# A change to a kernel

A Trainium2 kernel in raw Bass for eight cores. Each change is traced through the code before it is run; then its result is given, and at the end why.

## The inputs

From the reference program:

~~~python
D_MODEL = 2048
BATCH = 8
SEQ = 2048
DEPTH = 1
HEAD_DIM = 64
MIX_WIDTH = D_MODEL
DIFF_WIDTH = MIX_WIDTH // 2
DIFF_HEADS = DIFF_WIDTH // (2 * HEAD_DIM)
SWA_WIDTH = MIX_WIDTH - DIFF_WIDTH
SWA_Q_HEADS = SWA_WIDTH // HEAD_DIM
SWA_KV_HEADS = SWA_Q_HEADS // 4
SWA_GROUP = SWA_Q_HEADS // SWA_KV_HEADS
WINDOW = 128
Q_BLOCK = 128
D_FF = -(-8 * D_MODEL // (3 * 256)) * 256
RMS_EPS = 1e-5
DIFF_Q_COLS = DIFF_HEADS * 2 * HEAD_DIM
DIFF_K_COLS = DIFF_HEADS * 2 * HEAD_DIM
DIFF_V_COLS = DIFF_HEADS * 2 * HEAD_DIM
SWA_Q_COLS = SWA_Q_HEADS * HEAD_DIM
SWA_K_COLS = SWA_KV_HEADS * HEAD_DIM
SWA_V_COLS = SWA_KV_HEADS * HEAD_DIM
IN_COLS = DIFF_Q_COLS + DIFF_K_COLS + DIFF_V_COLS + SWA_Q_COLS + SWA_K_COLS + SWA_V_COLS
def setup_inputs(seed: int = 0) -> dict:
    key = jax.random.key(seed)
    ks = jax.random.split(key, 16)
    f32 = jnp.float32
    nrm = lambda k, shape, s: jax.random.normal(k, shape, f32) * s
    return {
        "x": nrm(ks[0], (BATCH, SEQ, D_MODEL), 1.0),
        "attn_norm_w": 1.0 + nrm(ks[1], (DEPTH, D_MODEL), 0.02),
        "w_in": nrm(ks[2], (DEPTH, D_MODEL, IN_COLS), D_MODEL ** -0.5),
        "lambda_q1": nrm(ks[3], (DEPTH, HEAD_DIM), 0.1),
        "lambda_k1": nrm(ks[4], (DEPTH, HEAD_DIM), 0.1),
        "lambda_q2": nrm(ks[5], (DEPTH, HEAD_DIM), 0.1),
        "lambda_k2": nrm(ks[6], (DEPTH, HEAD_DIM), 0.1),
        "subln_w": 1.0 + nrm(ks[7], (DEPTH, 2 * HEAD_DIM), 0.02),
        "sinks": nrm(ks[8], (DEPTH, SWA_Q_HEADS), 0.5),
        "w_out": nrm(ks[9], (DEPTH, MIX_WIDTH, D_MODEL), MIX_WIDTH ** -0.5),
        "ffn_norm_w": 1.0 + nrm(ks[10], (DEPTH, D_MODEL), 0.02),
        "w_gate": nrm(ks[11], (DEPTH, D_MODEL, D_FF), D_MODEL ** -0.5),
        "w_up": nrm(ks[12], (DEPTH, D_MODEL, D_FF), D_MODEL ** -0.5),
        "w_down": nrm(ks[13], (DEPTH, D_FF, D_MODEL), D_FF ** -0.5),
        "final_norm_w": 1.0 + nrm(ks[14], (D_MODEL,), 0.02),
    }
~~~

## The kernel

This version passes the check below. Parts that the changes do not touch are left out, as marked.

~~~python
import math
from dataclasses import dataclass, field
import numpy as np
import concourse.bass as bass
import concourse.mybir as mybir
from concourse.bass_utils import run_bass_kernel_spmd
F32 = mybir.dt.float32
BF16 = mybir.dt.bfloat16
AF = mybir.ActivationFunctionType
ALU = mybir.AluOpType
AX = mybir.AxisListType
S = 2048
D = 2048
NK = 16
GT = 512
EPS = 1e-5
LAMBDA_INIT = 0.8 - 0.6 * math.exp(-0.3 * 0)
SLOPE_D = [2.0 ** (-8.0 * (h + 1) / 8) for h in range(8)]
SLOPE_S = [2.0 ** (-8.0 * (h + 1) / 16) for h in range(16)]
NSLOT = 5
# ... lines 21 to 26 stand in the diff
VBUF = [0, 0, 1, 1, 0, 0] + [1] * 8 + [0, 0]
VSET = {4: 2, 6: 4, 14: 3}
def heads_of(u):
# ... lines 30 to 32 left out
def qk_columns():
    cols = [np.arange(128) + h * 128 for h in range(8)]
# ... lines 35 to 41 left out
def v_columns():
    cols = [np.concatenate([np.arange(128) + 2048 + h * 128 for h in (a, a - 1)]) for a in (7, 5, 3, 1)]
# ... lines 44 to 52 left out
class Dense:
    kind: str
    a: int
    tg: int
    pieces: list
    unit: int = 0
    count: int = 16
    cost: float = 1.0
# ... lines 61 to 66 stand in the diff
    job: int
    mms: list
    exps: list
    blocks: list
    masks: list
# ... lines 72 to 114 left out
class Plan:
    def __init__(self):
        self.steps = []
        self.groups = []
        self.items = []
        self.jobs = []
        self.pieces = []
        self.piece_last = []
        self.slot = []
        self.slot_turn = []
        self.empty = {"q": 0, "k": 0, "v": 0, "x2": 0, "g": 0, "u": 0}
        self.banks = list(range(8))
        self.turn = 0
        self.rest = []
# ... lines 129 to 131 left out
    def step(self, *s):
        self.steps.append(s)
    def bank(self):
        b = self.banks[self.turn % len(self.banks)]
        self.turn += 1
        return b
    def piece(self, *p):
        self.pieces.append(p)
        self.piece_last.append(-1)
        r = len(self.pieces) - 1
        slot = r if r <= NSLOT else (r - 1) % NSLOT
        self.slot.append(slot)
        self.slot_turn.append(self.slot[:r].count(slot) + 1)
        return r
    def follower(self, r):
        return None if r == NSLOT else r + NSLOT + (1 if r < NSLOT else 0)
    def begin(self, grp):
        n = len(self.groups)
        self.groups.append(grp)
        grp.bank = self.bank()
        grp.first = any(self.piece_last[r] < 0 for r in grp.pieces)
        kind = {"o": "x2", "d": "x2"}.get(grp.kind, grp.kind)
        self.empty[kind] += 1
        grp.seq = self.empty[kind]
        for r in grp.pieces:
            self.piece_last[r] = n
        return n
# ... lines 159 to 174 left out
    def whole(self, grp, empty=True):
        n = self.begin(grp)
        self.step("mm", n, 0, grp.count)
        if empty:
            self.step("ev", n)
        self.release(n)
        return n
    def release(self, n):
        for r in self.groups[n].pieces:
            if r in self.final and self.final[r] == id(self.groups[n]):
                if self.follower(r) is not None:
                    self.step("ld", self.follower(r))
    def stretch(self, groups):
        assert not self.rest
        self.rest = groups
        for grp in groups:
            for r in grp.pieces:
                self.final[r] = id(grp)
    def fill(self, cost):
        self.owed += cost
        while self.rest and self.owed >= 0.5:
            grp = self.rest[0]
            if self.done == 0:
                self.current = self.begin(grp)
                self.turned = 0
            k = min(grp.count - self.done, max(1, int(self.owed / grp.cost + 0.5)))
            ripe = [t for t in self.transposes if t[0] > 0]
            if ripe and self.turned < 2:
                at = grp.count * (2 + self.turned) // 4
                if self.done < at:
                    k = min(k, at - self.done)
                else:
                    self.transposes.remove(ripe[0])
                    self.step("tr", ripe[0][1], self.other_bank(grp.bank))
                    self.turned += 1
            self.step("mm", self.current, self.done, self.done + k)
            self.owed -= k * grp.cost
            self.done += k
            if self.done == grp.count:
                self.rest.pop(0)
                self.done = 0
                self.step("ev", self.current)
                self.release(self.current)
                self.after_group()
    def other_bank(self, b):
        return self.bank() if len(self.banks) > 2 else 1 - b
    def all_transposes(self):
        for t in self.transposes:
            self.step("tr", t[1], self.bank())
        self.transposes = []
# ... lines 225 to 227 left out
    def flush(self):
        self.fill(1e6)
        self.owed = 0.0
# ... lines 231 to 287 left out
        for _ in range(3):
            self.fill(3)
            self.later()
    def build(self):
        self.final = {}
        self.owed = 0.0
        self.due = []
# ... lines 295 to 297 left out
        self.banks, self.turn = [0, 1], 0
# ... lines 299 to 305 left out
        kept = self.rest[-2:]
        self.rest = self.rest[:-2]
        self.run_jobs([(nu - 2, g) for g in range(4)] + [(nu - 1, 0), (nu - 1, 1)], 6)
        self.flush()
        self.rest = kept
# ... lines 311 to 317 left out
    def opening(self):
# ... lines 319 to 322 left out
        waiting = []
        for tg in range(4):
            gq, gk = Dense("q", UNITS[0][1], tg, [q]), Dense("k", 8 + UNITS[0][1], tg, [k])
            gv = [Dense("v", a, 2 * tg + i, v[a], 2 * a, count=32, cost=0.5) for a in range(2) for i in range(2)]
            if tg == 3:
                for grp in (gq, gk, gv[1], gv[3]):
# ... lines 329 to 352 stand in the diff
        while self.due:
            self.later()
# ... lines 355 to 388 stand in the diff
    def outproj_b(self):
# ... lines 390 to 396 stand in the diff
            self.fill(16)
            self.square_last()
            if n in (1, 2):
                self.step("S", 4 + n - 1, self.bank())
            if n in (3, 4):
                self.step("B", 4 + n - 3, self.bank())
            for _ in range(2):
                if n >= 4 and h2 and (h2[0][0] == 0 or n >= 5):
                    self.step("h2", *h2.pop(0))
            if n >= 3:
                self.step("xl", n + 5)
        self.sums_out()
        assert not h2
    def ffn(self, half):
# ... lines 411 to 417 stand in the diff
                self.step("rl", j)
        count = 0
        for t, (f0, f1) in enumerate(THIRDS):
            for f in range(f0, f1):
                for kind in ("g", "u"):
                    r = self.piece("w" + kind, f)
                    self.final[r] = 0
                    pair = [Dense(kind, f, tg, [r]) for tg in tgs]
                    self.final[r] = id(pair[1])
                    for grp in pair:
# ... lines 428 to 433 left out
                        if count > 6 and h2:
                            self.step("h2", *h2.pop(0))
                            if len(h2) >= 3:
                                self.step("rl", 32 - len(h2) + 2)
                        if count > 6 and fo:
# ... lines 439 to 473 stand in the diff
    plan = Plan()
    steps, groups, items, jobs, pieces = plan.steps, plan.groups, plan.items, plan.jobs, plan.pieces
    def din(name, shape):
        return nc.dram_tensor(name, shape, F32, kind="ExternalInput").ap()
    xT = din("xT", [D, S])
# ... lines 479 to 483 left out
    wd = din("wd", [16, 128, 44 * 128])
# ... lines 485 to 497 left out
    X2 = at("X2", [128, NK, 1024], F32, at_a)
    stage = [at(f"stage{i}", [128, NK, GT], F32, at_b + i * 32768) for i in range(2)]
    OB = at("OB", [128, NK, S], BF16, at_b)
# ... lines 501 to 508 left out
    sq_in = at("sq_in", [128, 3, GT], F32, at_c + 33280)
    acc_in = [at(f"acc_in{i}", [128, GT], F32, at_c + 39424 + i * 2048) for i in range(2)]
    sqr = at("sqr", [128, 2, GT], F32, at_c)
    sg = at("sg", [128, 2, GT], F32, at_c + 4096)
    act = at("act", [128, 15, 1024], BF16, at_c + 8192)
    XS = at("XS", [128, 8, GT], F32, at_c + 16384)
    RS = at("RS", [128, 3, GT], F32, at_c + 39424)
    rbc = at("rbc", [128, 4, GT], F32, at_e)
# ... lines 517 to 519 left out
    def const(name, shape, dt):
        n = 2 if dt == BF16 else 4
        for q in shape[1:]:
            n *= q
        t = at(name, shape, dt, place["at"])
        place["at"] += (n + 31) // 32 * 32
        return t
# ... lines 527 to 535 left out
    nw = par[:, 0:48].rearrange("p (a k) -> p a k", a=3)
    sinkbc = par[:, 48:64]
    sublnbc = par[:, 64:192]
    lam4 = par[:, 192:448].rearrange("p (a e) -> p a e", a=4)
    ones = const("ones", [128, 4], F32)
# ... lines 541 to 548 stand in the diff
    vq = const("vq", [128, 4], F32)
    rq = const("rq", [128, 4], F32)
    den = const("den", [128, 2, 4], F32)
    rden = const("rden", [128, 2, 4], F32)
    assert place["at"] <= 16481 + 212863, place["at"]
    ps = nc.alloc_psum_tensor("ps", [128, 8, GT], F32)
    def sem(name):
        return nc.alloc_semaphore(name)
    s_set_pool, s_set_dve, s_set_act = sem("s_set_pool"), sem("s_set_dve"), sem("s_set_act")
# ... lines 558 to 563 stand in the diff
    s_rl = [sem(f"s_rl{i}") for i in range(3)]
    s_st = [sem(f"s_st{d}") for d in range(NK)]
    s_sl = sem("s_sl")
    s_dg = sem("s_dg")
    s_qk = sem("s_qk")
    s_pv = sem("s_pv")
    s_tr = sem("s_tr")
    s_S, s_B = sem("s_S"), sem("s_B")
    s_sq = sem("s_sq")
    s_rb = sem("s_rb")
    s_vev = sem("s_vev")
# ... lines 575 to 586 left out
    s_x2 = sem("s_x2")
# ... lines 588 to 590 left out
    s_rs = sem("s_rs")
    s_rq = sem("s_rq")
    s_von = sem("s_von")
    exp_end, mk_end, diff_seq = [], [], {}
    ne = nm = 0
    for it in items:
        e = []
        for m in range(2):
            ne += len(it.exps)
            e.append(ne)
        exp_end.append(e)
        nm += 1 if it.masks else 0
        mk_end.append(nm)
# ... lines 604 to 610 stand in the diff
    for s in steps:
        if s[0] == "ev":
            grp = groups[s[1]]
            kind = {"k": "q", "d": "o"}.get(grp.kind, grp.kind)
            seq[kind] += 1
            grp.seq = seq[kind]
# ... lines 617 to 623 stand in the diff
    for i, it in enumerate(items):
        for (kt, q, col) in it.blocks:
# ... lines 626 to 636 left out
        return Vs[:, kt, 2 * u[1] + m, :]
    def pv_place(n, m, q):
# ... lines 639 to 646 stand in the diff
        s = plan.slot[r]
        return wr[:, s, :] if s < NSLOT else wx[:]
    def pe_program():
        freed = [None] * 8
        st = {"tr": 0, "x2": 0, "glu": 0, "third": -1}
        def take(b, sem_, value):
            if freed[b] is not None:
                PE.wait_ge(*freed[b])
            freed[b] = (sem_, value)
        def inputs(n, grp, i):
            if grp.kind == "q" and grp.unit == 0:
                PE.wait_ge(s_hT, grp.tg * 16 + i + 1)
            if grp.kind == "o" and i == 0 and grp.a == 0 and grp.tg % 2 == 0:
                PE.wait_ge(s_oT, st["tr"])
            if grp.kind == "g" and i == 0 and grp.a == 0:
                PE.wait_ge(s_h2, 16 * (grp.tg + 1) if grp.tg < 2 else 64)
            if grp.kind == "d" and i == 0 and st["third"] != (grp.tg // 2, grp.k0):
                PE.wait_ge(s_glu, st["glu"] - 2)
            if grp.kind == "d" and i == grp.count - 1 and st["third"] != (grp.tg // 2, grp.k0):
                PE.wait_ge(s_glu, st["glu"])
                st["third"] = (grp.tg // 2, grp.k0)
        def dense(n, a, b):
# ... lines 669 to 680 stand in the diff
                    ins = PE.matmul(out=ps[:, grp.bank, j * 256:(j + 1) * 256], lhsT=hT[:, k, t:t + 128],
                                    rhs=w[:, k % 8 * 256:(k % 8 + 1) * 256], start=(i == 0), stop=(k == 15),
                                    skip_group_check=True)
# ... lines 684 to 691 stand in the diff
                st["glu"] += 1
        def scores(i):
            it = items[i]
            n, g, first, last = jobs[it.job]
            u = UNITS[n]
            if it.first:
                PE.wait_ge(s_qke, max(qk_ready["q", q_row(u), g], qk_ready["k", k_row(u), g]))
            for m in range(2):
                take(score_bank(i, m), s_exp, exp_end[i][m])
            for x, (kt, q0, nq, col) in enumerate(it.mms):
                for m in range(2):
                    r = slice(m * 64, (m + 1) * 64)
                    c = (4 * g + q0) * 128
                    ins = PE.matmul(out=ps[:, score_bank(i, m), col:col + nq * 128],
# ... lines 706 to 709 left out
        def values(i):
            it = items[i]
            n, g, first, last = jobs[it.job]
# ... lines 713 to 724 left out
            for x, (kt, q, col) in enumerate(it.blocks):
                for m in range(2):
# ... lines 727 to 729 left out
                    ins = PE.matmul(out=ps[:, b, c:c + w], lhsT=pT[:, i % 3, m, col:col + 128], rhs=v,
# ... lines 731 to 733 left out
        def transposes(j, b):
# ... lines 735 to 737 left out
            if UNITS[n][0] == "d":
                PE.wait_ge(s_obf, diff_seq[j])
            else:
                PE.wait_ge(s_fr, j + 1)
            tp = ps[:, b, 0:256].bitcast(BF16)
            for q in range(4):
# ... lines 744 to 760 stand in the diff
            ins.then_inc(s_B, 1)
        PE.wait_ge(s_set_pool, 12)
        PE.wait_ge(s_von, 2)
        for s in steps:
            if s[0] == "mm":
# ... lines 766 to 776 left out
    def act_program():
        st = {"e": 0, "ring": 0, "tr": 0}
        def exps(i):
# ... lines 780 to 784 left out
            for m in range(2):
                ACT.wait_ge(s_qk, 2 * i + m + 1)
                for (col, nc_, b) in it.exps:
                    ACT.activation(out=pT[:, i % 3, m, col:col + nc_], in_=ps[:, score_bank(i, m), col:col + nc_],
                                   func=AF.Exp, scale=0.125, bias=bias[:, b[m]:b[m] + 1]).then_inc(s_exp, 1)
# ... lines 790 to 804 stand in the diff
            if grp.kind == "v":
                ACT.wait_ge(s_dg, n + 1)
                if grp.a < 2:
                    ACT.wait_ge(s_rs, grp.tg // 2 + 1)
                for j in range(2):
                    t = 2 * grp.tg + j
                    src = ps[:, grp.bank, j * 256:(j + 1) * 256]
                    if grp.a < 4:
                        dst, src = Vd[VBUF[grp.unit]][:, t, :, 0:128], src.rearrange("p (h e) -> p h e", h=2)
                    else:
                        dst, src = Vs[:, t, :, 0:64], src.rearrange("p (h e) -> p h e", h=4)
                    ins = ACT.activation(out=dst, in_=src, func=AF.Copy, scale=rst[:, t // 4, t % 4:t % 4 + 1])
# ... lines 817 to 823 left out
        def output(j, b):
            n, g, first, last = jobs[j]
# ... lines 826 to 836 left out
        for s in steps:
            if s[0] == "x":
                for k in range(8 * s[2], 8 * s[2] + 8):
                    if k % 4 == 0:
                        ACT.wait_ge(s_x[s[1] % 2][k // 4], 16 * (s[1] // 2 + 1))
# ... lines 842 to 844 left out
            elif s[0] == "qk":
                exps(s[1])
            elif s[0] == "ev":
                empty(s[1])
# ... lines 849 to 858 stand in the diff
                if sid in (4, 5):
                    ACT.wait_ge(s_qke, 104)
                elif sid in (6, 7):
                    ACT.wait_ge(s_h2, 32)
                elif sid in (8, 9):
# ... lines 864 to 870 stand in the diff
        sq_at = {}
        def chained(ins):
            ins.then_inc(s_dch, 1)
            st["dch"] += 1
        def add_square(sid, k):
            DVE.wait_ge(s_sq, sq_at[sid, k])
# ... lines 877 to 884 stand in the diff
            for k in range(8 * half, 8 * half + 8):
                if k % 4 == 0:
                    DVE.wait_ge(s_x[tg % 2][k // 4], 16 * (tg // 2 + 1))
                DVE.tensor_scalar(out=hT[:, k, tg * GT:(tg + 1) * GT], in0=stage[tg % 2][:, k, :],
                                  scalar1=nw[:, 0, k:k + 1], scalar2=None, op0=ALU.mult).then_inc(s_hT, 1)
                st["sq"] += 1
                sq_at[tg, k] = st["sq"]
                if k >= 2:
                    add_square(tg, k - 1)
            if half:
                add_square(tg, NK - 1)
        def empty(n):
# ... lines 897 to 903 stand in the diff
                DVE.wait_ge(s_dg, n + 1)
                dst = Qb[grp.unit % 2] if grp.kind == "q" else Kb[KBUF[grp.unit]]
                DVE.tensor_tensor(out=dst[:, grp.tg * GT:(grp.tg + 1) * GT], in0=src, in1=rbc[:, grp.tg, :],
                                  op=ALU.mult).then_inc(s_qke, 1)
            elif grp.kind == "u":
# ... lines 909 to 911 left out
                DVE.wait_ge(s_sil, grp.seq)
                DVE.wait_ge(s_dg, n + 1)
                f = grp.a - THIRDS[grp.a // 15][0]
                DVE.tensor_tensor(out=act[:, f, grp.tg % 2 * GT:(grp.tg % 2 + 1) * GT],
                                  in0=sg[:, (grp.seq - 1) % 2, :], in1=src, op=ALU.mult).then_inc(s_glu, 1)
            else:
                if grp.kind == "o" and grp.tg >= 2:
                    j = 2 * grp.a + grp.tg - 2
# ... lines 920 to 926 stand in the diff
                    else:
                        DVE.wait_ge(s_xa[grp.a], 16 if grp.tg < 2 else 32)
                    st["x2"][grp.tg, grp.a] = grp.seq
                DVE.wait_ge(s_dg, n + 1)
                DVE.tensor_tensor(out=dst, in0=src, in1=dst, op=ALU.add).then_inc(s_x2, 1)
        def mask(i):
            it = items[i]
            DVE.wait_ge(s_exp, exp_end[i][1])
            for x, (col, nb, which) in enumerate(it.masks):
                tile = (maskC if which == "C" else maskP)[:]
                for m in range(2 if nb > 1 else 1):
                    if nb > 1:
                        blk = pT[:, i % 3, m, col:col + nb * 128].rearrange("p (q e) -> p q e", e=128)
                        ins = DVE.tensor_tensor(out=blk, in0=blk, in1=tile.unsqueeze(1).broadcast_to([128, nb, 128]),
                                                op=ALU.mult)
                    else:
                        blk = pT[:, i % 3, :, col:col + 128]
                        ins = DVE.tensor_tensor(out=blk, in0=blk, in1=tile.unsqueeze(1).broadcast_to([128, 2, 128]),
# ... lines 945 to 974 left out
        def window_output(j, u, last):
# ... lines 976 to 985 left out
            for m in range(2):
                ins = DVE.tensor_tensor(out=obf[:, j % NOBF, :, m * 64:(m + 1) * 64], in0=o[m][:, :, 0:64],
                                        in1=rden[:, m, :].unsqueeze(2).broadcast_to([128, 4, 64]), op=ALU.mult)
            ins.then_inc(s_fr, 1)
        def normalised(j):
# ... lines 991 to 993 left out
            for q in range(4):
                ins = DVE.scalar_tensor_tensor(out=obf[:, j % NOBF, q, :], in0=ost[:, q, :], scalar=rq[:, q:q + 1],
                                               in1=sublnbc, op0=ALU.mult, op1=ALU.mult)
            ins.then_inc(s_obf, 1)
        def ffn_input(tg, k):
            if tg < 2:
                if k == 0:
                    DVE.wait_ge(s_rb, 4 + tg + 1)
                    DVE.wait_ge(s_x2, 32)
                src = tile_of(tg, k)
            else:
                j = 2 * k + tg - 2
                if j == 0:
                    DVE.wait_ge(s_rb, 8)
                DVE.wait_ge(s_rl[j % 3], 16 * (j // 3 + 1))
# ... lines 1009 to 1020 stand in the diff
            DVE.tensor_tensor(out=lam4[:, 0, :], in0=lam4[:, 0, :], in1=lam4[:, 1, :], op=ALU.mult).then_inc(s_set_dve, 1)
            DVE.tensor_tensor(out=lam4[:, 2, :], in0=lam4[:, 2, :], in1=lam4[:, 3, :], op=ALU.mult).then_inc(s_set_dve, 1)
# ... lines 1023 to 1026 left out
            for h in range(7, 1, -1):
                b = BIAS_AT["g", h, -3]
                DVE.tensor_scalar(out=bias[:, b:b + 16], in0=Tg[:], scalar1=SLOPE_D[h], scalar2=None,
                                  op0=ALU.mult).then_inc(s_set_dve, 1)
# ... lines 1031 to 1048 left out
        for s in steps:
# ... lines 1050 to 1052 left out
                    constants()
            elif s[0] == "ev":
                empty(s[1])
# ... lines 1056 to 1062 stand in the diff
            elif s[0] == "f1":
                n, g, first, last = jobs[s[1]]
                if UNITS[n][0] == "d":
                    diff_output(s[1], last)
                else:
                    window_output(s[1], UNITS[n], last)
            elif s[0] == "f1b":
                if s[1] in diff_seq:
                    head_squares(s[1])
            elif s[0] == "f2":
# ... lines 1073 to 1084 stand in the diff
                final(*s[1:])
    def pool_program():
        st = {"set": 0}
        def made(ins):
            ins.then_inc(s_set_pool, 1)
            st["set"] += 1
        def selected(tile, op, fill, base_, pattern, cm):
            POOL.wait_ge(s_set_pool, st["set"])
            made(POOL.affine_select(out=tile[:], in_=tile[:], compare_op=op, fill=fill, base=base_, pattern=pattern,
                                    channel_multiplier=cm))
        def source(name, a, *more):
# ... lines 1096 to 1099 left out
            if name == "wd":
                f0, f1 = THIRDS[more[0]]
                return wd[a][:, f0 * 128:f1 * 128], (f1 - f0) * 128
            return {"wo": wo, "wg": wg, "wu": wu}[name][a], 2048
        def load(r):
            if r >= len(pieces):
                return
            if r > NSLOT:
# ... lines 1108 to 1116 stand in the diff
        selected(identf, ALU.not_equal, 1.0, 0, [[-1, 128]], 1)
        made(POOL.memset(ones[:], 1.0))
        made(POOL.memset(nh[:], -0.5))
        made(POOL.memset(maskC[:], 1.0))
        selected(maskC, ALU.is_ge, 0.0, 0, [[1, 128]], -1)
        made(POOL.memset(maskP[:], 1.0))
        selected(maskP, ALU.is_ge, 0.0, -1, [[-1, 128]], 1)
        made(POOL.iota(Tg[:], pattern=[[-128, 16]], base=128, channel_multiplier=1,
                       allow_small_or_imprecise_dtypes=True))
        made(POOL.iota(Td[:], pattern=[[-128, 5]], base=-64, channel_multiplier=1,
# ... lines 1127 to 1132 stand in the diff
            if s[0] == "ld" and s[1] > NSLOT:
# ... lines 1134 to 1140 stand in the diff
                    POOL.wait_ge(s_vq, diff_seq[j])
                    POOL.tensor_tensor(out=rq[:], in0=vq[:], in1=nh[:], op=ALU.pow).then_inc(s_rq, 1)
                if j == first4:
                    POOL.wait_ge(s_pv, last3 + 1)
                    POOL.memset(Vs[:, :, :, 64:66], 1.0).then_inc(s_von, 1)
    def sp_program():
# ... lines 1147 to 1152 stand in the diff
            for q in range(4):
                SP.dma_start(out=stage[tg % 2][:, 4 * q:4 * q + 4, :],
                             in_=xT_k[:, 4 * q:4 * q + 4, tg * GT:(tg + 1) * GT]).then_inc(s_x[tg % 2][q], 16)
        def second_half_x(j):
            d, tg = j // 2, 2 + j % 2
            if j >= 8:
                SP.wait_ge(s_xt[j % 8], 16 * (j // 8))
                SP.wait_ge(s_sq, sq_at[(j - 8) // 2, 2 + j % 2])
            SP.dma_start(out=XS[:, j % 8, :],
                         in_=xT[d * 128:(d + 1) * 128, tg * GT:(tg + 1) * GT]).then_inc(s_xl[j % 8], 16)
        SP.dma_start(out=par[:], in_=params).then_inc(s_par, 16)
        x_load(0)
        for tg in range(1, 4):
            x_load(tg)
        for s in steps:
            if s[0] == "xa":
                SP.wait_ge(s_dg, 144)
                for d in range(NK):
                    SP.dma_start(out=X2[:, d, :], in_=xT[d * 128:(d + 1) * 128, 0:1024]).then_inc(s_xa[d], 16)
            elif s[0] == "xb":
                SP.wait_ge(s_pv, len(items))
                for j in range(8):
                    second_half_x(j)
            elif s[0] == "xl":
# ... lines 1177 to 1188 stand in the diff
                SP.wait_ge(s_xt[j % 8], 16 * (j // 8 + 1))
                if j < 3:
                    SP.wait_ge(s_tr, 64)
                else:
# ... lines 1193 to 1203 stand in the diff
                SP.dma_start(out=X2[:, d, :].rearrange("p (t n) -> p t n", t=2),
# ... lines 1205 to 1211 stand in the diff
    pool_program()
    sp_program()
    return nc
# ... lines 1215 to 1240 left out
~~~

## The check

Each version is built for the chip and then run in the instruction-level simulator with its race detector on. The run must end, and the outputs must be finite and agree with the reference within bounds. A version can fail by a data race, a semaphore race, a deadlock, NaN or inf, wrong values, a read of memory that it has not written, or a refusal by the build. The simulator fills memory that was never written with NaN and refuses most reads of bytes that still belong to an earlier tile.

## Change 1, to the kernel above

~~~diff
--- before.py
+++ after.py
@@ -21,6 +21,8 @@
 NOBF = 3
 LAG = 2
 THIRDS = [(0, 15), (15, 30), (30, 44)]
+SPANS = [(t, 0, GT) for _ in range(2) for t in range(4)] + [(0, 0, GT), (1, 0, GT), (2, 0, GT), (3, 0, 256), (3, 256, GT)]
+NSPAN = len(SPANS)
 UNITS = ([("d", h) for h in range(7, 1, -1)] + [("w", c, i) for c in range(2) for i in range(4)]
          + [("d", 1), ("d", 0)])
 KBUF = [0, 1, 0, 1, 0, 1] + [0] * 4 + [1] * 4 + [0, 1]
@@ -61,6 +63,8 @@
     first: bool = False
     k0: int = 0
     bank: int = 0
+    cols: tuple = (0, GT)
+    sid: int = -1
     seq: int = 0
 @dataclass
 class Item:
@@ -329,24 +333,25 @@
                     for r in grp.pieces:
                         self.final[r] = id(grp)
             self.step("x", tg, 0)
-            for n in waiting:
+            for n in waiting[:2]:
                 self.step("ev", n)
             self.step("x", tg, 1)
-            waiting = [self.begin(gq), self.begin(gk)]
+            for n in waiting[2:]:
+                self.step("ev", n)
             if tg == 0:
+                waiting = [self.begin(gq), self.begin(gk)]
                 for i in range(NK):
                     for n in waiting:
                         self.step("mm", n, i, i + 1)
                 self.step("S", tg, self.bank())
+                waiting.append(self.whole(gv[0], False))
+                self.step("B", tg, self.bank())
+                waiting += [self.whole(x, False) for x in gv[1:]]
             else:
-                self.step("mm", waiting[0], 0, NK)
-                self.release(waiting[0])
                 self.step("S", tg, self.bank())
-                self.step("mm", waiting[1], 0, NK)
-                self.release(waiting[1])
-            waiting.append(self.whole(gv[0], False))
-            self.step("B", tg, self.bank())
-            waiting += [self.whole(x, False) for x in gv[1:]]
+                waiting = [self.whole(gq, False)]
+                self.step("B", tg, self.bank())
+                waiting += [self.whole(x, False) for x in [gk] + gv]
         for n in waiting:
             self.step("ev", n)
     def outproj_a(self, nu):
@@ -355,34 +360,33 @@
         groups = []
         for d in range(NK):
             r = self.piece("wo", d)
-            groups += [Dense("o", d, tg, [r]) for tg in range(2)]
-        head, tail = groups[:12], groups[12:]
+            groups += [Dense("o", d, tg, [r], sid=4 + tg) for tg in range(2)]
         for grp in groups:
             for r in grp.pieces:
                 self.final[r] = id(grp)
         self.hooks = [self.square_last]
         self.sums = []
-        self.rest = head
+        self.rest = groups[:12]
         self.all_transposes()
         self.run_jobs([(nu - 1, 3)], 12)
         self.drain()
         self.flush()
-        while self.due:
+        self.banks = list(range(8))
+        self.rest = groups[12:]
+        for _ in range(3):
+            self.fill(8)
             self.later()
-        self.all_transposes()
+        self.flush()
         self.step("xb")
-        self.banks = list(range(8))
-        self.rest = tail
-        self.flush()
         self.sums_out()
         self.hooks = []
+        assert not self.transposes and not self.due
     def square_last(self):
         grp = self.groups[-1]
-        which = 2 if grp.kind == "d" else 1
-        self.step("sq", which, grp.tg, grp.a)
+        self.step("sq", grp.sid, grp.a)
         self.sums_out()
         if grp.a:
-            self.sums.append((which, grp.tg, grp.a))
+            self.sums.append((grp.sid, grp.a))
     def sums_out(self):
         while self.sums:
             self.step("ac", *self.sums.pop(0))
@@ -390,7 +394,7 @@
         groups = []
         for d in range(NK):
             r = self.piece("wo", d)
-            groups += [Dense("o", d, tg, [r]) for tg in (2, 3)]
+            groups += [Dense("o", d, tg, [r], sid=4 + tg) for tg in (2, 3)]
         self.stretch(groups)
         h2 = [(tg, k) for tg in (0, 1) for k in range(NK)]
         for n in range(32):
@@ -411,7 +415,7 @@
         tgs = (2 * half, 2 * half + 1)
         n = 0
         h2 = [(tg, k) for k in range(NK) for tg in (2, 3)] if half == 0 else []
-        fo = [(0, d, tg) for d in range(NK) for tg in (0, 1)] if half == 1 else []
+        fo = [(8 + tg, d) for d in range(NK) for tg in (0, 1)] if half == 1 else []
         sid = 6 if half == 0 else 8
         for j in range(3):
             if half == 0:
@@ -439,35 +443,46 @@
                             self.step("fo", *fo.pop(0))
                             if len(fo) % 2 == 0:
                                 self.step("xr", 15 - len(fo) // 2)
-            last = half == 1 and t == 2
-            order = [(d, tg) for d in range(NK) for tg in tgs]
-            if last:
-                order = [(d, tg) for tg in tgs for d in range(NK)]
+                    if half == 1 and t == 2 and f % 2:
+                        self.step("lw", (f - f0) // 2)
             self.sums = []
-            fb = [(1, d, 2) for d in range(NK)]
-            r = -1
-            for i, (d, tg) in enumerate(order):
-                if last or i % 2 == 0:
-                    r = self.piece("wd", d, t)
-                grp = Dense("d", d, tg, [r], count=f1 - f0, k0=t)
-                self.final[r] = id(grp) if last or i % 2 else 0
-                self.whole(grp)
-                if t == 2:
-                    self.square_last()
-                if last and i == 17:
-                    self.step("S", 10, self.bank())
-                if last and i == 19:
-                    self.step("B", 10, self.bank())
-                if last and i > 20:
-                    for _ in range(2):
-                        if fb:
-                            self.step("fo", *fb.pop(0))
+            if half == 1 and t == 2:
+                self.last_third()
+                break
+            for d in range(NK):
+                r = self.piece("wd", d, t)
+                pair = [Dense("d", d, tg, [r], count=f1 - f0, k0=t, sid=8 + tg) for tg in tgs]
+                self.final[r] = id(pair[1])
+                for grp in pair:
+                    self.whole(grp)
+                    if t == 2:
+                        self.square_last()
             self.sums_out()
-        if half == 1:
-            self.step("S", 11, self.bank())
-            self.step("B", 11, self.bank())
+    def last_third(self):
+        for d in range(7, NK):
+            self.step("lw", d)
+        fo = []
+        for sid in range(10, NSPAN):
+            tg, c0, c1 = SPANS[sid]
             for d in range(NK):
-                self.step("fo", 1, d, 3)
+                self.whole(Dense("d", d, tg, [], count=14, k0=2, cols=(c0, c1), sid=sid))
+                self.square_last()
+                if sid > 10 and d == 1:
+                    self.step("S", sid - 1, self.bank())
+                if sid > 10 and d == 3:
+                    self.step("B", sid - 1, self.bank())
+                    fo += [(sid - 1, x) for x in range(NK)]
+                if fo:
+                    self.step("fo", *fo.pop(0))
+                if fo and sid == 12:
+                    self.step("fo", *fo.pop(0))
+            self.sums_out()
+        for f in fo:
+            self.step("fo", *f)
+        self.step("S", NSPAN - 1, self.bank())
+        self.step("B", NSPAN - 1, self.bank())
+        for d in range(NK):
+            self.step("fo", NSPAN - 1, d)
 def build_nc():
     nc = bass.Bass("TRN2", target_bir_lowering=False)
     PE, ACT, DVE, POOL, SP = nc.tensor, nc.scalar, nc.vector, nc.gpsimd, nc.sync
@@ -541,8 +556,8 @@
     nh = const("nh", [128, 4], F32)
     lsm = const("lsm", [128, 8], F32)
     nlam = const("nlam", [128, 1], F32)
-    vv = const("vv", [128, 12, 4], F32)
-    rst = const("rst", [128, 12, 4], F32)
+    vv = const("vv", [128, NSPAN, 4], F32)
+    rst = const("rst", [128, NSPAN, 4], F32)
     rr = const("rr", [128, 2, 4], F32)
     rn = const("rn", [128, 4], F32)
     ssq = const("ssq", [128, 4], F32)
@@ -558,6 +573,7 @@
     s_par = sem("s_par")
     s_x = [[sem(f"s_x{i}{q}") for q in range(4)] for i in range(2)]
     s_w = [sem(f"s_w{i}") for i in range(NSLOT + 1)]
+    s_wl = [sem(f"s_wl{d}") for d in range(NK)]
     s_xa = [sem(f"s_xa{d}") for d in range(NK)]
     s_xl = [sem(f"s_xl{i}") for i in range(8)]
     s_xt = [sem(f"s_xt{i}") for i in range(8)]
@@ -604,7 +620,7 @@
     for j, (n, g, a, b) in enumerate(jobs):
         if UNITS[n][0] == "d":
             diff_seq[j] = len(diff_seq) + 1
-    ac_done = [15, 30, 45, 60, 90, 90, 120, 120, 150, 150, 165, 180]
+    ac_done = [15, 30, 45, 60, 90, 90, 120, 120, 150, 150, 165, 180, 195]
     n_sum = {"q": s_qke, "k": s_qke, "v": s_vev, "o": s_x2, "d": s_x2, "g": s_sil, "u": s_glu}
     seq = {"q": 0, "v": 0, "o": 0, "g": 0, "u": 0}
     qk_ready, v_ready, x2_at = {}, {}, {}
@@ -617,7 +633,7 @@
             if kind == "q":
                 qk_ready[grp.kind, grp.a, grp.tg] = grp.seq
             if grp.kind == "o" or grp.kind == "d" and grp.k0 == 2:
-                x2_at[1 if grp.kind == "o" else 2, grp.tg, grp.a] = grp.seq
+                x2_at[grp.sid, grp.a] = grp.seq
             if kind == "v":
                 v_ready[grp.a, grp.tg] = grp.seq
     last_of = {}
@@ -639,8 +655,16 @@
         if UNITS[n][0] == "w":
             return 5 + m, q * 66
         return (5 + m, q * 130) if q < 3 else (7, m * 130)
-    def tile_of(tg, d):
-        return X2[:, d, (tg % 2) * GT:(tg % 2 + 1) * GT]
+    def tile_of(tg, d, c0=0, c1=GT):
+        return X2[:, d, tg % 2 * GT + c0:tg % 2 * GT + c1]
+    def acc_of(sid):
+        tg, c0, c1 = SPANS[sid]
+        return acc_in[tg % 2][:] if sid < 4 else rbc[:, 2 + tg % 2, c0:c1]
+    def rbc_of(sid):
+        tg, c0, c1 = SPANS[sid]
+        return rbc[:, tg if sid < 4 else tg % 2, c0:c1]
+    def kept(d, f):
+        return OB[:, d % 8 * 2 + f // 7, d // 8 * 1024 + f % 7 * 128:d // 8 * 1024 + (f % 7 + 1) * 128]
     def score_bank(i, m):
         return 2 + (2 * i + m) % 3
     def slot(r):
@@ -669,12 +693,14 @@
             grp = groups[n]
             if a == 0:
                 take(grp.bank, n_sum[grp.kind], grp.seq)
+                if not grp.pieces and grp.sid == 10:
+                    PE.wait_ge(s_wl[grp.a], 32)
                 if grp.first:
                     for r in grp.pieces:
                         PE.wait_ge(s_w[plan.slot[r]], 16 * plan.slot_turn[r])
             for i in range(a, b):
                 inputs(n, grp, i)
-                w = slot(grp.pieces[i // 8 % 2 if grp.kind == "v" else 0])
+                w = slot(grp.pieces[i // 8 % 2 if grp.kind == "v" else 0]) if grp.pieces else None
                 if grp.kind == "v":
                     j, k = i // 16, i % 16
                     t = (2 * grp.tg + j) * 128
@@ -684,8 +710,10 @@
                 else:
                     rhs = {"q": hT, "k": hT, "d": act}.get(grp.kind, OB)
                     c = (grp.tg % 2 if grp.kind == "d" else grp.tg) * GT
-                    ins = PE.matmul(out=ps[:, grp.bank, :], lhsT=w[:, i * 128:(i + 1) * 128],
-                                    rhs=rhs[:, i, c:c + GT], start=(i == 0), stop=(i == grp.count - 1))
+                    c0, c1 = grp.cols
+                    ins = PE.matmul(out=ps[:, grp.bank, c0:c1],
+                                    lhsT=w[:, i * 128:(i + 1) * 128] if grp.pieces else kept(grp.a, i),
+                                    rhs=rhs[:, i, c + c0:c + c1], start=(i == 0), stop=(i == grp.count - 1))
                 if i == grp.count - 1:
                     ins.then_inc(s_dg, 1)
             if grp.kind == "u" and b == grp.count:
@@ -744,17 +772,18 @@
                 ins = PE.transpose(out=tp[:, q * 128:(q + 1) * 128], in_=obf[:, j % NOBF, q, :], identity=ident[:])
             ins.then_inc(s_tr, 1)
         def sums(sid, b):
-            acc = acc_in[sid % 2] if sid < 4 else rbc[:, 2 + sid % 2, :]
+            acc = acc_of(sid)
+            n = (SPANS[sid][2] - SPANS[sid][1]) // 128
             take(b, s_v, sid + 1)
             PE.wait_ge(s_ac, ac_done[sid])
-            for j in range(4):
+            for j in range(n):
                 ins = PE.matmul(out=ps[:, b, j:j + 1], lhsT=acc[:, j * 128:(j + 1) * 128], rhs=ones[:, 0:1],
                                 start=(j == 0), stop=True, skip_group_check=True)
             ins.then_inc(s_S, 1)
         def spread(sid, b):
             take(b, s_rb, sid + 1)
             PE.wait_ge(s_rs, sid + 1)
-            for j in range(4):
+            for j in range((SPANS[sid][2] - SPANS[sid][1]) // 128):
                 ins = PE.matmul(out=ps[:, b, j * 128:(j + 1) * 128],
                                 lhsT=rst[:, sid, j:j + 1].broadcast_to([128, 128]), rhs=identf[:],
                                 start=(j == 0), stop=True, skip_group_check=True)
@@ -790,15 +819,15 @@
         def square(sid, k, src):
             if k == 0:
                 if sid >= 2:
-                    ACT.wait_ge(s_S, sid - 1)
-                dst = acc_in[sid % 2][:] if sid < 4 else rbc[:, 2 + sid % 2, :]
+                    ACT.wait_ge(s_S, min(sid - 1, 10))
+                dst = acc_of(sid)
             else:
                 r = st["ring"]
                 st["ring"] += 1
                 n = 3 if sid < 4 else 2
                 if r >= n:
                     ACT.wait_ge(s_ac, r - n + 1)
-                dst = sq_in[:, r % 3, :] if sid < 4 else sqr[:, r % 2, :]
+                dst = sq_in[:, r % 3, :] if sid < 4 else sqr[:, r % 2, SPANS[sid][1]:SPANS[sid][2]]
             ACT.activation(out=dst, in_=src, func=AF.Square).then_inc(s_sq, 1)
         def empty(n):
             grp = groups[n]
@@ -849,10 +878,10 @@
             elif s[0] == "tr":
                 output(*s[1:])
             elif s[0] == "sq":
-                which, tg, d = s[1:]
-                ACT.wait_ge(s_x2, x2_at[which, tg, d])
-                src = XS[:, (2 * d + tg - 2) % 8, :] if which == 1 and tg >= 2 else tile_of(tg, d)
-                square(4 * which + tg, d, src)
+                sid, d = s[1:]
+                tg, c0, c1 = SPANS[sid]
+                ACT.wait_ge(s_x2, x2_at[sid, d])
+                square(sid, d, XS[:, (2 * d + tg - 2) % 8, :] if sid in (6, 7) else tile_of(tg, d, c0, c1))
             elif s[0] == "B":
                 sid, b = s[1:]
                 ACT.wait_ge(s_B, sid + 1)
@@ -864,7 +893,7 @@
                     ACT.wait_ge(s_h2, 64)
                 elif sid >= 10:
                     ACT.wait_ge(s_fo, 32)
-                ACT.activation(out=rbc[:, sid if sid < 4 else sid % 2, :], in_=ps[:, b, :],
+                ACT.activation(out=rbc_of(sid), in_=ps[:, b, 0:SPANS[sid][2] - SPANS[sid][1]],
                                func=AF.Copy).then_inc(s_rb, 1)
     def dve_program():
         st = {"sq": 0, "ac": 0, "dch": 0, "h2": 0, "x2": {}}
@@ -877,8 +906,8 @@
             if st["ac"]:
                 DVE.wait_ge(s_ac, st["ac"])
             r = st["ac"]
-            acc = acc_in[sid % 2][:] if sid < 4 else rbc[:, 2 + sid % 2, :]
-            src = sq_in[:, r % 3, :] if sid < 4 else sqr[:, r % 2, :]
+            acc = acc_of(sid)
+            src = sq_in[:, r % 3, :] if sid < 4 else sqr[:, r % 2, SPANS[sid][1]:SPANS[sid][2]]
             st["ac"] += 1
             DVE.tensor_tensor(out=acc, in0=acc, in1=src, op=ALU.add).then_inc(s_ac, 1)
         def prepare(tg, half):
@@ -897,7 +926,7 @@
             grp = groups[n]
             if grp.kind in ("v", "g"):
                 return
-            src = ps[:, grp.bank, :]
+            src = ps[:, grp.bank, grp.cols[0]:grp.cols[1]]
             if grp.kind in ("q", "k"):
                 if grp.unit == 0:
                     DVE.wait_ge(s_rb, grp.tg + 1)
@@ -920,7 +949,7 @@
                     DVE.wait_ge(s_xl[j % 8], 16 * (j // 8 + 1))
                     dst = XS[:, j % 8, :]
                 else:
-                    dst = tile_of(grp.tg, grp.a)
+                    dst = tile_of(grp.tg, grp.a, *grp.cols)
                     before = st["x2"].get((grp.tg, grp.a))
                     if before:
                         DVE.wait_ge(s_x2, before)
@@ -1009,12 +1038,13 @@
                 src = RS[:, j % 3, :]
             DVE.scalar_tensor_tensor(out=OB[:, k, tg * GT:(tg + 1) * GT], in0=src, scalar=nw[:, 1, k:k + 1],
                                      in1=rbc[:, tg % 2, :], op0=ALU.mult, op1=ALU.mult).then_inc(s_h2, 1)
-        def final(half, d, tg):
+        def final(sid, d):
+            tg, c0, c1 = SPANS[sid]
             if d == 0:
-                DVE.wait_ge(s_rb, 8 + tg + 1)
-            DVE.wait_ge(s_x2, x2_at[2, tg, d])
-            dst = tile_of(tg, d)
-            DVE.scalar_tensor_tensor(out=dst, in0=dst, scalar=nw[:, 2, d:d + 1], in1=rbc[:, tg % 2, :],
+                DVE.wait_ge(s_rb, sid + 1)
+            DVE.wait_ge(s_x2, x2_at[sid, d])
+            dst = tile_of(tg, d, c0, c1)
+            DVE.scalar_tensor_tensor(out=dst, in0=dst, scalar=nw[:, 2, d:d + 1], in1=rbc_of(sid),
                                      op0=ALU.mult, op1=ALU.mult).then_inc(s_fo, 1)
         def constants():
             DVE.wait_ge(s_par, 16)
@@ -1056,7 +1086,8 @@
             elif s[0] == "S":
                 sid, b = s[1:]
                 DVE.wait_ge(s_S, sid + 1)
-                DVE.tensor_scalar(out=vv[:, sid, :], in0=ps[:, b, 0:4], scalar1=1.0 / D, scalar2=EPS, op0=ALU.mult,
+                n = (SPANS[sid][2] - SPANS[sid][1]) // 128
+                DVE.tensor_scalar(out=vv[:, sid, 0:n], in0=ps[:, b, 0:n], scalar1=1.0 / D, scalar2=EPS, op0=ALU.mult,
                                   op1=ALU.add).then_inc(s_v, 1)
             elif s[0] == "mk":
                 mask(s[1])
@@ -1073,12 +1104,10 @@
                 if s[1] in diff_seq:
                     normalised(s[1])
             elif s[0] == "sq":
-                which, tg, d = s[1:]
                 st["sq"] += 1
-                sq_at[4 * which + tg, d] = st["sq"]
+                sq_at[s[1], s[2]] = st["sq"]
             elif s[0] == "ac":
-                which, tg, d = s[1:]
-                add_square(4 * which + tg, d)
+                add_square(*s[1:])
             elif s[0] == "h2":
                 ffn_input(*s[1:])
             elif s[0] == "fo":
@@ -1108,9 +1137,19 @@
                 POOL.wait_ge(s_dg, plan.piece_last[before[r]] + 1)
             src, n = source(*pieces[r])
             POOL.dma_start(out=slot(r)[:, 0:n], in_=src).then_inc(s_w[plan.slot[r]], 16)
+        def load_kept(d):
+            if d == 0:
+                POOL.wait_ge(s_dg, last_in[0] + 1)
+            if d == 8:
+                POOL.wait_ge(s_dg, last_in[1] + 1)
+            for h in range(2):
+                f0 = (THIRDS[2][0] + 7 * h) * 128
+                c = d // 8 * 1024
+                POOL.dma_start(out=OB[:, d % 8 * 2 + h, c:c + 896], in_=wd[d][:, f0:f0 + 896]).then_inc(s_wl[d], 16)
         before = {plan.follower(r): r for r in range(len(pieces))}
-        for r in range(NSLOT + 1):
-            load(r)
+        last_in = [max(n for n, grp in enumerate(groups) if grp.kind == "u" and grp.tg // 2 == h) for h in range(2)]
+        load(0)
+        load(1)
         made(POOL.memset(ident[:], 0.0))
         selected(ident, ALU.not_equal, 1.0, 0, [[-1, 128]], 1)
         made(POOL.memset(identf[:], 0.0))
@@ -1127,6 +1166,9 @@
                        allow_small_or_imprecise_dtypes=True))
         for i in range(2):
             POOL.memset(Vd[i][:, :, :, 128:130], 1.0).then_inc(s_von, 1)
+        POOL.wait_ge(s_x[0][3], 16)
+        for r in range(2, NSLOT + 1):
+            load(r)
         last3 = max(b for (n, g, a, b) in jobs if n == 3)
         first4 = min(j for j, (n, g, a, b) in enumerate(jobs) if n == 4)
         for s in steps:
@@ -1134,7 +1176,11 @@
                 load(s[1])
             elif s[0] == "S":
                 POOL.wait_ge(s_v, s[1] + 1)
-                POOL.tensor_tensor(out=rst[:, s[1], :], in0=vv[:, s[1], :], in1=nh[:], op=ALU.pow).then_inc(s_rs, 1)
+                n = (SPANS[s[1]][2] - SPANS[s[1]][1]) // 128
+                POOL.tensor_tensor(out=rst[:, s[1], 0:n], in0=vv[:, s[1], 0:n], in1=nh[:, 0:n],
+                                   op=ALU.pow).then_inc(s_rs, 1)
+            elif s[0] == "lw":
+                load_kept(s[1])
             elif s[0] == "f1b":
                 j = s[1]
                 if j in diff_seq:
@@ -1147,6 +1193,8 @@
         st = {"fo": 0, "sq": 64}
         sq_at = {}
         def x_load(tg):
+            if tg == 1:
+                SP.wait_ge(s_x[0][3], 16)
             if tg >= 2:
                 SP.wait_ge(s_hT, 16 * (tg - 1))
                 SP.wait_ge(s_sq, 16 * (tg - 1))
@@ -1177,12 +1225,12 @@
                 if s[1] < 32:
                     second_half_x(s[1])
             elif s[0] == "sq":
-                which, tg, d = s[1:]
+                sid, d = s[1:]
                 st["sq"] += 1
-                if which == 1 and tg >= 2:
-                    j = 2 * d + tg - 2
-                    sq_at[d, tg] = st["sq"]
-                    SP.wait_ge(s_x2, x2_at[1, tg, d])
+                if sid in (6, 7):
+                    j = 2 * d + sid - 6
+                    sq_at[d, sid - 4] = st["sq"]
+                    SP.wait_ge(s_x2, x2_at[sid, d])
                     SP.dma_start(out=x2s[j], in_=XS[:, j % 8, :]).then_inc(s_xt[j % 8], 16)
             elif s[0] == "rl":
                 j = s[1]
@@ -1193,11 +1241,12 @@
                     SP.wait_ge(s_h2, 32 + j - 2)
                 SP.dma_start(out=RS[:, j % 3, :], in_=x2s[j]).then_inc(s_rl[j % 3], 16)
             elif s[0] == "fo":
-                half, d, tg = s[1:]
+                sid, d = s[1:]
+                tg, c0, c1 = SPANS[sid]
                 st["fo"] += 1
                 SP.wait_ge(s_fo, st["fo"])
-                SP.dma_start(out=out[d * 128:(d + 1) * 128, tg * GT:(tg + 1) * GT],
-                             in_=tile_of(tg, d)).then_inc(s_st[d] if half == 0 else s_sl, 16)
+                SP.dma_start(out=out[d * 128:(d + 1) * 128, tg * GT + c0:tg * GT + c1],
+                             in_=tile_of(tg, d, c0, c1)).then_inc(s_st[d] if sid < 10 else s_sl, 16)
             elif s[0] == "xr":
                 d = s[1]
                 SP.wait_ge(s_st[d], 32)
@@ -1205,7 +1254,7 @@
                              in_=x2s[2 * d:2 * d + 2].rearrange("j p n -> p j n")).then_inc(s_xa[d], 16)
         for d in range(NK):
             SP.wait_ge(s_st[d], 32)
-        SP.wait_ge(s_sl, 16 * 32)
+        SP.wait_ge(s_sl, 16 * 16 * (NSPAN - 10))
     pe_program()
     act_program()
     dve_program()
~~~

### Trace

1. The diff, hunk by hunk.
- `SPANS`: 13 entries. sid 0-3 and 4-7 are full width; 8, 9, 10 are tg 0, 1, 2; 11 and 12 are the halves of tg 3. `Dense` gains `cols`, `sid`.
- `opening`: order of `S`, `B`, q, k, v and `ev`; PSUM banks in turn.
- `outproj_a`, `square_last`, `outproj_b`: sid in place of `which`; all 8 banks taken earlier.
- `ffn`: `lw` steps, and `last_third` with weights kept in `OB`.
- `vv`, `rst` grow; `s_wl[16]`; `ac_done`, `x2_at`, `acc_of`, `rbc_of`, `kept`.
- PE, ACT, DVE: column ranges; the `s_S` wait clamped to 10.
- POOL: `load_kept`; loads 2 to 5 after `s_x[0][3]`. SP: `x_load(1)` waits on the same; outputs by span.

2. Opening banks. tg 0 takes q 0, k 1, S 2, v 3, B 4, v 5-7: eight. tg 1 takes S 0, q 1, B 2, k 3, v 4-7. S(1) in bank 0 calls `take`, waiting for q's `s_qke`. That `ev` stands after `x(1,0)` in DVE order and needs `s_rb >= 1`, which B(0), earlier on PE and ACT, gives. S(1) needs the sums of `x(1,0)` and `x(1,1)`, both before it on DVE. q waits `s_hT` up to 32 for tg 1, and k and v follow it on PE. No cycle here.

3. Startup loads. Does POOL's wait block anything PE needs? `PE.wait_ge(s_set_pool, 12)` and `s_von` 2 are met by instructions before `POOL.wait_ge(s_x[0][3], 16)`, and SP issues `x_load(0)` unconditionally. The later increment of that semaphore, x_load(2), waits on `s_hT` 16, so it follows the first. Closed.

4. `outproj_a` uses banks 5-7 while `later` steps remain. The bodies of `later` and `drain`, and `values`' `take` lines, are left out. The printed `take` guards each bank use on PE; the relative step order cannot be decided.

5. Span sums. sid 10 writes `rbc[:, 2]` after `s_S >= 9`, so S(8) has read it. sids 11 and 12 write separate halves of `rbc[:, 3]` after `s_S >= 10`, so S(9) has. The ring waits `s_ac >= r-1`, two slots. `ac_done` ends 165, 180, 195, 15 each. `B` for sid >= 10 waits `s_fo` 32, all final reads of `rbc` 0 and 1. For sid 11, `spread` writes 256 columns and ACT reads `0:256`. PE's group for sid 12 writes `ps[256:512]` and DVE reads the same columns. Consistent.

6. `final` and SP. x2_at[sid, d] is set only for k0 == 2. Half 1's thirds 0 and 1 carry sid 10 and 11 but are not recorded. `s_sl` expects 16*16*3 = 768, from 48 stores. `s_st[d]` gets two stores, 32. The fo list pops 13 in sid 11's loop, leaving 3, then up to two per trip. Counts match.

7. `kept` addresses. d = 0: rows 0, 1, columns 0:896. d = 9: rows 2, 3, columns 1024:1920. d = 15: rows 14, 15. Source `wd[d]` columns (30+7h)*128, ending at 44*128. The F32 to BF16 cast is issued from POOL, which the Trainium skill's DMA page requires for a cast. `load_kept(0)` waits `last_in[0] + 1`, so the first half's tokens are no longer read; d = 8 waits for the second half's last u. No overlap with live h2.

8. How often is each `lw d` emitted? In `ffn` the loops are `for f in range(f0, f1):` at 12 columns, `for kind in ("g", "u"):` at 16, and `r = self.piece("w" + kind, f)` and `for grp in pair:` at 20. The new `if half == 1 and t == 2 and f % 2:` stands at 20, so it is in the body of the `kind` loop, not after it. With f0 = 30: f = 31, kind g emits `lw 0`; kind u emits `lw 0` again. f = 37 emits `lw 3` twice; f = 43 emits `lw 6` twice. `last_third` emits 7 to 15 once.

9. Is the second `lw` harmless? Each `load_kept(0)` issues two DMAs, into `OB[:, 0, 0:896]` and `OB[:, 1, 0:896]`, each `.then_inc(s_wl[d], 16)`. The second call writes the same bytes. Its only wait, `POOL.wait_ge(s_dg, last_in[0] + 1)`, was met before the first call; for d = 1 to 6 there is no wait in `load_kept` at all. Between the calls POOL may run `ld`, which waits on `s_dg` of PE groups, and none of those groups waits on `s_wl`. So nothing orders the second write after the first has landed. The Trainium skill's DMA page says that two DMAs through the same engine or queue are not ordered and that only the completion semaphore orders them.

10. Could the consumer close it? PE does `PE.wait_ge(s_wl[grp.a], 32)` once, at sid 10. For d = 0 to 6 the semaphore receives 64. The value 32 can be met by one half's DMAs of both calls, or by the first call alone; in either case, at least for d = 5 and 6, some DMA into bytes PE reads through `kept(grp.a, i)` may still be in flight. No later wait on 64 exists, not for sid 11 or 12. The bytes would be equal in every writing, so the values would likely be right, yet the accesses are unordered. The wait is also one that different increments can meet, but it comes after the second write to the same bytes.

11. Remaining places. `vv` and `rst` go from 192 to 208 bytes each, padded to 224, 64 bytes more in all; the total cannot be formed. `grp.pieces` empty gives `first` False and no release, and `w` is None only where `kept` serves. `n = 2` for the halves narrows `vv`, `rst` and `nh` alike.

12. Weighing. The span arithmetic and the startup order close. The doubled `lw` is certain in the emitted program: the first repeated DMA into `OB[:, 0, 0:896]` is an unordered write over the earlier write, before PE's ambiguous `s_wl` wait is reached. The forecast is a report of a data race on `OB`; a semaphore race on `s_wl` is the next likely name for it.

Verdict before the run: it fails with a data race (chance of passing: 10 in 100).

### Result

The version failed with a data race.

~~~text
RaceCondition: Single-core race (core 0)
WRITE(OB_47) without proper synchronization with prior op WRITE(OB_47) that updates s_wl0 to 16, but this WRITE only waited on s_wl0 >= 0. Both are SDMA packets (numbered per (queue, engine) ring, over the whole run, in the order their producers registered them): prior is packets on SWDGE queue 0 (qPoolDynamic) engines 0,1,2,3,4,5,6,7,8,9,10,11,12,13,14,15 (#304 on engine 0); current is packets on SWDGE queue 0 (qPoolDynamic) engines 0,1,2,3,4,5,6,7,8,9,10,11,12,13,14,15 (#307 on engine 0): same ring (engine 0), but no packet from #304 up to (not including) #307 carries DMB or WB, and a bit on [cut]
Prior Instruction I-26929 :  PL DMACopy out=[dt.bfloat16@OB_47_set:[[32768, 128], [1, 896]]] in=[dt.float32@wd_set+3840:[[5632, 128], [1, 896]]] queue=qPoolDynamic mode=Copy oob_is_err=True cce_op=AluOpType.bypass single_packet=False ant_dge_precooked=False  update:S[s_wl0]+=16
Current Instruction I-26934 :  PL DMACopy out=[dt.bfloat16@OB_47_set:[[32768, 128], [1, 896]]] in=[dt.float32@wd_set+3840:[[5632, 128], [1, 896]]] queue=qPoolDynamic mode=Copy oob_is_err=True cce_op=AluOpType.bypass single_packet=False ant_dge_precooked=False  update:S[s_wl0]+=16
~~~

## Trying a fix

Steps 8 to 10 found it: the `lw` lines stand in the `kind` loop, so `lw 0` is emitted twice. #304 and #307 on engine 0 are both calls' writes of `OB[:, 0, 0:896]` from `wd_set+3840`, 30 * 128; the second waited only on `s_wl0 >= 0`. The ring sentence is cut.

~~~diff
--- before.py
+++ after.py
@@ -444,6 +444,6 @@
                             if len(fo) % 2 == 0:
                                 self.step("xr", 15 - len(fo) // 2)
-                    if half == 1 and t == 2 and f % 2:
-                        self.step("lw", (f - f0) // 2)
+                if half == 1 and t == 2 and f % 2:
+                    self.step("lw", (f - f0) // 2)
             self.sums = []
             if half == 1 and t == 2:
~~~

One `lw` now follows the u pair of each odd f: 31 to 43 give d 0 to 6, and `last_third` gives 7 to 15. Each `s_wl[d]` receives exactly the 32 that PE waits for, and no row of `OB` is written twice by these loads. No space or other count changes. The remaining risk is a second fault hidden behind the first, in the left-out parts of `outproj_a` or in the span code; the printed counts there close. Chance of passing: 85 in 100.

The patched version passed the check.

The pass confirms that the doubled `lw` was the only fault that the check met. It also settles the left-out parts of `outproj_a` and the span code as far as the check goes; the patched version was not run on a chip. The patch cures the fault: the kept weights of d 0 to 5 are still issued among the steps of the last gate and up groups, those of d 6 to 15 after those steps, and only the repeated loads are gone. One sentence above is wrong as written: d and d + 8 write the same two rows of `OB`, in columns 0:896 and 1024:1920, so each row is written twice, and it is no byte that these loads write twice. No timing was taken.

## Why change 1 failed

The Trainium skill's DMA page gives the rule: a write of one DMA is not ordered after an earlier DMA's write on the same queue until the completion semaphore of the first has been waited for. A wait on `s_dg` that was already met says nothing of the earlier load's writes. Before the change, each piece `r` was loaded once, and a reload of its slot waited on `s_dg` for the last group that read the slot, and PE had waited on `s_w` before the first group that read it.

On a chip the reported pair writes equal bytes. The doubled count is the danger: `s_wl[5]` can reach 64, so 32 can come from four increments on each of eight engines while the other eight have landed nothing, and PE would read old `OB` bytes. The page warns of this; the load's early issue makes it unlikely, not run.

The trace in hindsight. Step 8 decided it, by the indentation at 20 columns, and step 9 gave the missing wait. Step 10 has one false phrase and one wrong reason. "The value 32 can be met by one half's DMAs of both calls": all 16 engines take part, and on each the second call's increment lands only after the first call's other half, so 32 cannot be those two alone; uneven engine progress, such as four increments from each of eight engines, is the true mix. "so the values would likely be right" may hold, but not for the reason given: equal rewrites do not help where an engine has landed nothing, and PE would read earlier bytes; it is the load's early issue that makes this unlikely. Step 6's "set only for k0 == 2" holds for the `d` groups alone: the `o` groups set `x2_at` too. Step 4 rested on left-out lines; the patched version's pass settles it as far as the check goes, and bears out the bank and startup findings of steps 2 and 3. The semaphore fault that step 12 named as next likely is gone there too, since each `s_wl[d]` gets just 32.

To carry over. When a change adds a load step inside nested generator loops, count how often each index is emitted, and compare the total increments of its semaphore with the value the consumer waits for.
